# A change to a kernel

A Trainium2 kernel in raw Bass. Each change is traced through the code before it is run; then its result is given, and at the end why.

## The inputs

From the reference program:

~~~python
D_MODEL = 1024
BATCH = 1
SEQ = 128
DEPTH = 4
DEC_BATCH = 1
DEC_SEQ = 256
PAST_LEN = 128
GRID_W = 64
N_MIXERS = 3
N_ATTN_LAYERS = (DEPTH + 2) // 3
N_POOL_LAYERS = (DEPTH + 1) // 3
N_RET_LAYERS = DEPTH // 3
HEAD_DIM = 128
N_HEADS = D_MODEL // HEAD_DIM
N_KV_HEADS = 2
Q_BLOCK = 128
ROPE_THETA = 10000.0
POOL_WINDOWS = (2, 4, 8, 16)
POOL_GROUP = D_MODEL // 4
RET_HEADS = 8
RET_DK = D_MODEL // RET_HEADS
RET_DV = 2 * RET_DK
RET_CHUNK = 128
N_GROUPS = 4
EXPERTS_PER_GROUP = 4
N_EXPERTS = N_GROUPS * EXPERTS_PER_GROUP
D_EXPERT = 256
TOP_K_IN_GROUP = 2
EPS = 1e-6
kernel_name = 'hybrid_diffusion_trunk_step'
~~~

The reference program's inputs, by name, type and shape:

~~~text
x_prompt: float32 [1, 128, 1024]
x_sample: float32 [1, 256, 1024]
cache_k: float32 [1, 2, 128, 2, 128]
cache_v: float32 [1, 2, 128, 2, 128]
state_ret: float32 [1, 1, 2, 8, 128, 256]
c: float32 [1, 1024]
c_ctx: float32 [1024]
norm1: float32 [4, 1024]
norm2: float32 [4, 1024]
w_ada: float32 [4, 1024, 6144]
b_ada: float32 [4, 6144]
attn_w_qkv: float32 [2, 1024, 1536]
attn_q_norm: float32 [2, 128]
attn_k_norm: float32 [2, 128]
attn_w_o: float32 [2, 1024, 1024]
pool_w: float32 [1, 4, 256, 256]
pool_scale: float32 [1, 1024]
ret_w_in: float32 [1, 1024, 6144]
ret_decay_logit: float32 [1, 2, 8]
ret_norm: float32 [1, 2048]
ret_w_out: float32 [1, 2048, 1024]
moe_w_router_g: float32 [4, 1024, 4]
moe_b_router_g: float32 [4, 4]
moe_w_router_e: float32 [4, 1024, 16]
moe_b_router_e: float32 [4, 16]
moe_w_gate: float32 [4, 16, 1024, 256]
moe_w_up: float32 [4, 16, 1024, 256]
moe_w_down: float32 [4, 16, 256, 1024]
norm_f: float32 [1024]
~~~

## The kernel

This version passes the check below. Parts that the changes do not touch are left out, as marked.

~~~python
from contextlib import ExitStack
import numpy as np
D = 1024
KD = D // 128
SEQ, DEC, PAST = 128, 256, 128
TILES = (SEQ + DEC) // 128
T = TILES * 128
COND = (0, 1, 1)
DEPTH = 4
HEADS, KV, HD = 8, 2, 128
NQKV = (HEADS + 2 * KV) * HD
NQK = HEADS + KV
RH, RK, RV = 8, 128, 256
GROUPS, PER = 4, 4
EXPERTS = GROUPS * PER
FE = 256
CAP = 64
SLOTS = 2 * CAP
PAIRS = EXPERTS // 2
SUB = 32
ROWS = PAIRS + 1
QUADS = 6
UNITS = 4 * QUADS
# ... lines 24 to 30 stand in the diff
PW = PAD + SEQ + PAD + PAD + DEC + PAD
POFF = (PAD, 3 * PAD + SEQ, 3 * PAD + SEQ + 128)
WINDOWS = (2, 4, 8, 16)
def shape_constants():
    p = np.arange(128, dtype=np.float32)
    ident = np.eye(128, dtype=np.float32)
    tri = (p[:, None] < p[None, :]).astype(np.float32)
    iota = np.broadcast_to(p, (128, 128))
    sel = (p[:, None] % 32 == np.arange(2)[None, :]).astype(np.float32)
# ... lines 40 to 46 left out
    first = np.broadcast_to(CAP + SUB * np.arange(UNITS, dtype=np.float32), (128, UNITS))
    slot0 = CAP * np.arange(EXPERTS, dtype=np.float32)
    past0 = EXPERTS * CAP - CAP - slot0
    base = np.concatenate([ident, tri, iota, sel, tie, caps, halfpow, quad, steps, lower, first,
# ... lines 51 to 70 left out
def expert_layouts(inputs):
    both = np.stack([np.asarray(inputs["moe_w_" + n]) for n in ("gate", "up")], axis=2)
    both = both.reshape(DEPTH, EXPERTS, 2, 128, 2, KD // 2, FE).transpose(4, 0, 1, 3, 2, 5, 6)
    down = np.asarray(inputs["moe_w_down"]).reshape(DEPTH, EXPERTS, 2, 128, D).transpose(0, 1, 3, 2, 4)
    return {"gate_up_halves": np.ascontiguousarray(both).reshape(2, DEPTH, EXPERTS, 128, KD * FE),
            "down_rows": np.ascontiguousarray(down).reshape(DEPTH, EXPERTS, 128, 2 * D)}
def build_trunk(nc, A, O, depth=DEPTH):
# ... lines 78 to 81 left out
    ds = bass.ds
    PE, V, S, G = nc.tensor, nc.vector, nc.scalar, nc.gpsimd
    size = lambda shape: 4 * int(np.prod(shape))
    top = [-(-nc.sbuf_base // 64) * 64]
    def place(name, shape, dt=F, at=None):
        off = top[0] if at is None else at
        if at is None:
# ... lines 89 to 92 left out
    x = keep("x", [TILES, D])
    ring_at = top[0]
    panel = [keep(f"panel{i}", [KD, 512]) for i in range(4)]
    gu_ring = [place(f"gate_up_weights{i}", [2, 2, KD // 2, FE], at=ring_at + i * size([KD, 512]))[0] for i in range(4)]
    dn_at = top[0]
    dn_ring = [keep(f"down_weights{i}", [2, D]) for i in range(4)]
    dn2_at = dn_at + 2 * size([2, D])
    ada_ring = panel[2:4] + [place("ada_panel_third", [KD, 512], at=dn_at)[0]]
    gate_at = top[0]
    gate_bc = keep("mixer_gate", [2, D])
    tmp_at = top[0]
    tmp = keep("residual_term", [2, 512])
    mraw = keep("ada_raw", [DEPTH, 48, 2])
# ... lines 106 to 109 left out
    cond = keep("cond_columns", [KD, 62])
# ... lines 111 to 113 left out
    mpan = keep("ada_panel_rows", [WIDE])
# ... lines 115 to 155 left out
    (rqkv, rg, rkd, rqf, rqb, rST, rs0, rs1, rso, rof, kret), _ = region(
        ("ret_qkv_sb", [TILES, 512]), ("ret_gate", [TILES, RV]), ("ret_k_decayed", [4, RK]),
        ("ret_q_fwd", [2, 128]), ("ret_q_bwd", [2, 128]), ("ret_scoresT", [TILES, 128]),
        ("ret_state_in", [2, RV]), ("ret_state_mid", [2, RV]), ("ret_state_out", [2, RV]),
        ("ret_o", [TILES, RV]), ("k_ret_sb", [6 * 128 + 2]), start=mix0)
# ... lines 161 to 182 left out
    ident, tri, iota = kb[:, 0:128], kb[:, 128:256], kb[:, 256:384]
    sel = kb[:, 384:386]
# ... lines 185 to 193 left out
    biasT = vT[:, 96:288]
    ps = [nc.alloc_psum_tensor(f"bank{i}", [128, 512], F) for i in range(8)]
    sems = {}
    def sem(name):
        if name not in sems:
            sems[name] = nc.alloc_semaphore(name)
        return sems[name]
    panels = [("ada", 0, 0), ("ada", 0, 1)]
    in_retention = lambda l: l == 2
    FIRST_ADA = 4
    STATIC_ADA = 3 * WIDE_P
    WOVEN = STATIC_ADA - 5
    STACKS = ((0, FIRST_ADA), (FIRST_ADA, WIDE_P), (WIDE_P, 2 * WIDE_P), (2 * WIDE_P, WOVEN), (WOVEN, STATIC_ADA))
# ... lines 207 to 224 left out
    LATE = [i for i in range(4) if i != first_panel["mix", 1] % 2]
    def released(s):
        kind, l, i = panels[s]
        if kind == "ada":
            return sem("ada_product"), l * WIDE_P + i + 1
# ... lines 230 to 248 left out
        CREDIT.update(ret_in_sb=1, ret_gate_sb=1, ret_yT_sb=1, ret_O_ps=1, state_stored=16)
# ... lines 250 to 253 left out
    def atleast(eng, name, n):
        eng.wait_ge(sem(name), n + CREDIT.get(name, 0))
# ... lines 256 to 271 left out
    def load_panel(sp, s, src_of, i=0, per=0):
        dst = panel[s % 2]
# ... lines 274 to 276 left out
    def panel_source(kind, l, i):
        a = l // 3
        if kind == "ada":
            width = WIDE if l < 3 else ADA_N
            return lambda d: [(d[:, :, 0:width], ada_w[l, :, :, ds(i * width, width)])]
# ... lines 282 to 291 left out
    def ret_qkv_source(h):
        return lambda d: [(d[:, :, 0:RK], rin_w[0, :, :, ds(h * RK, RK)]),
                          (d[:, :, RK:2 * RK], rin_w[0, :, :, ds(h * RK + RH * RK, RK)]),
                          (d[:, :, 2 * RK:512], rin_w[0, :, :, ds(h * RV + 2 * RH * RK, RV)])]
    def ret_gate_source(h):
        return lambda d: [(d[:, :, 0:RV], rin_w[0, :, :, ds(h * RV + 2 * RH * RK + RH * RV, RV)])]
    def at_e(w, l, e):
        return w[l, e] if isinstance(e, int) else w[l, ds(e, 1)].rearrange("o p c -> (o p) c")
# ... lines 300 to 304 left out
    def load_down(sp, l, e, slot, landed):
        sp.dma_start(dn_ring[slot][:], at_e(dn_w, l, e).rearrange("p (c n) -> p c n", n=D)).then_inc(sem(landed), 16)
    def load_row(sp, l, q, e0, e1, ready=(None, None)):
        for half in range(2):
            for s, e in enumerate((e0, e1)):
                if half == 0 and ready[s] is not None:
# ... lines 311 to 316 left out
    def _(sp):
        def load_ada(idx):
            l, i = divmod(idx, WIDE_P)
            d, a = panel_source("ada", l, i)(panel[idx] if idx < 2 else ada_ring[(idx - 2) % 3])[0]
            if idx >= 5:
                sp.wait_ge(sem("ada_product"), idx - 2)
            sp.dma_start(d, a).then_inc(sem(f"panel_landed{idx}" if idx < 2 else f"ada_landed{(idx - 2) % 3}"), 48)
        def load_late(idx):
            j = (idx - 2) % 3
            d, a = panel_source("ada", 2, idx - 2 * WIDE_P)(panel[LATE[j]])[0]
            if idx >= WOVEN + 3:
                sp.wait_ge(sem("ada_product"), idx - 2)
            sp.dma_start(d, a).then_inc(sem(f"ada_landed{j}"), 48)
        def load_gates(l):
            sp.wait_ge(sem("gate_rows_stored"), 16 * (l - 1))
            for into, v, name in ((gate_bc, 0, "mixer_gate_landed"), (moe_gate, 1, "moe_gate_landed")):
                sp.dma_start(into[:], gate_rows[v:v + 1].broadcast_to([128, 2, D])).then_inc(sem(name), 16)
        def load_next(s):
            sp.wait_ge(*released(s - 2))
# ... lines 336 to 342 stand in the diff
        sp.dma_start(kb[:], A["k_base"]).then_inc(sem("const_landed"), 16)
        load_ada(0)
        load_ada(1)
# ... lines 346 to 349 left out
        f = first_panel["mix", 0]
# ... lines 351 to 361 left out
        for l in range(depth):
            f = first_panel["mix", l]
# ... lines 364 to 373 left out
            if l % 3 == 2:
                for j in range(2):
                    load_ret_ada(l + 1, j, j)
                load_gates(l)
                with sp.Fori(0, RH - 1) as h:
                    sp.wait_ge(sem("ret_qkv"), h + 1)
# ... lines 380 to 391 stand in the diff
            else:
                if l == 0:
                    free = {(idx - 2) % 3: idx + 1 for idx in range(WOVEN - 3, WOVEN)}
                    load_row(sp, l, 0, 0, 1, ((sem("ada_product"), free[0]), (sem("ada_product"), free[1])))
                    sp.wait_ge(sem("ada_product"), free[2])
                    load_row_down(sp, l, 0, 0, 1)
                elif l == 1:
                    for idx in range(WOVEN, STATIC_ADA):
                        load_late(idx)
                    last_late = {LATE[(idx - 2) % 3]: idx + 1 for idx in range(STATIC_ADA - 3, STATIC_ADA)}
                    load_row(sp, l, 0, 0, 1, tuple((sem("ada_product"), last_late[s]) for s in GU_OF[0]))
# ... lines 403 to 410 left out
            load_row(sp, l, 1, 2, 3, tuple(released(last[s]) if s in last else (sem("ada_product"), STATIC_ADA)
# ... lines 412 to 467 left out
        atleast(sp, "state_stored", 16 * RH)
# ... lines 469 to 478 left out
    def pe_broadcast(bank, v, c, half):
        for q in range(4):
            last = PE.matmul(ps[bank][:, q * 128:(q + 1) * 128],
                             mods[:, v * KD + 4 * half + q, c:c + 1].broadcast_to([128, 128]), ident,
                             start=True, stop=True)
        return last
    def pe_gate_bc(pe, n, v, banks):
# ... lines 486 to 503 stand in the diff
            pe.wait_ge(sem(f"panel_landed{idx}"), 48)
        else:
            pe.wait_ge(sem(f"ada_landed{(idx - 2) % 3}"), 48 * ((idx - 2) // 3 + 1))
        src = panel[idx] if idx < 2 else ada_ring[(idx - 2) % 3] if idx < WOVEN else panel[LATE[(idx - 2) % 3]]
        i, (lo, hi) = [(i, s) for i, s in enumerate(STACKS) if s[0] <= idx < s[1]][0]
        at = 30 - 2 * (idx - lo)
        if idx == lo and i:
            atleast(pe, "ada_mod", i)
        for kk in range(2):
            for g in range(4):
                last = PE.matmul(ps[7][32 * g:32 * g + 32, :], cond[:, 2 * g + kk, at:at + 32], src[:, 2 * g + kk, :],
                                 start=idx == lo and kk == 0, stop=idx == hi - 1 and kk == 1)
        last.then_inc(sem("ada_product"), 1)
    def pe_static_columns(pe, i):
        atleast(pe, "ada_evac", i + 1)
        for c in range(WIDE // 128):
            last = PE.matmul(ps[7][:, 32 * c:32 * c + 32], mpan[:, c * 128:(c + 1) * 128], quad, start=True, stop=True)
        last.then_inc(sem("ada_col"), 1)
    def pe_project(pe, s, t, nk, lhs, bank):
        for k in range(nk):
            last = PE.matmul(ps[bank][:], lhs(k, t), panel[s % 2][:, k, :], start=k == 0, stop=k == nk - 1)
        last.then_inc(sem("proj_done"), 1)
    def pe_attention(pe, l):
        f, a = first_panel["mix", l], l // 3
        def turn(heads, banks):
            for h in heads:
# ... lines 530 to 533 left out
                for t in range(TILES):
                    last = PE.transpose(b[:, t * 128:(t + 1) * 128], qkv[:, t, h * HD:(h + 1) * HD], ident)
                if h >= HEADS:
                    last = PE.transpose(b[:, 384:512], ckv[:, 0, (h - HEADS) * HD:(h - HEADS + 1) * HD], ident)
# ... lines 538 to 632 left out
    def pe_pool(pe, l):
        f = first_panel["mix", l]
# ... lines 635 to 642 left out
        for idx in range(WOVEN, STATIC_ADA):
            pe_static_product(pe, idx)
        for half in range(2):
# ... lines 646 to 650 left out
            for t in range(TILES):
                for g in range(2):
                    for c in range(2):
                        q = 2 * (2 * half + g) + c
                        last = PE.matmul(ps[3 * half + t][:, g * 256:(g + 1) * 256],
                                         uT[:, q, POFF[t]:POFF[t] + 128], panel[f % 2][:, q, 0:256],
                                         start=c == 0, stop=c == 1)
                last.then_inc(sem("proj_done"), 1)
# ... lines 659 to 687 stand in the diff
                                     hT[:, k, t * 128:(t + 1) * 128], panel[(f + 1) % 2][:, k, 0:256],
# ... lines 689 to 695 stand in the diff
                PE.transpose(ps[5][:, t * 128:(t + 1) * 128], rq[:, t, :], ident)
# ... lines 697 to 703 stand in the diff
                                 rqT[:, t * 128:(t + 1) * 128], start=True, stop=True)
            last.then_inc(sem("ret_S_ps"), 1)
            pe.wait_ge(sem("ret_kd"), h + 1)
            for n, t in enumerate((0, 0, 1, 2)):
# ... lines 708 to 714 stand in the diff
            PE.matmul(ps[7][:, 0:256], rST[:, 0, :], rv[:, 0, :], start=True, stop=True)
            PE.matmul(ps[7][:, 256:512], rST[:, 1, :], rv[:, 1, :], start=True, stop=False)
            PE.matmul(ps[7][:, 256:512], rqf[:, 0, :], rs0[:, 0, :], start=False, stop=False)
            PE.matmul(ps[7][:, 256:512], rqb[:, 0, :], rs1[:, 1, :], start=False, stop=True)
            pe.wait_ge(sem("ret_state_out"), h + 1)
# ... lines 720 to 739 stand in the diff
            panel_landed(pe, s)
            for t in range(TILES):
                if (half, part, t) == (1, 1, 2):
                    pe_turn(pe, 2 * l + 1, 0)
                for k in range(8):
                    src = (yTe, yTo)[k % 2]
                    last = PE.matmul(ps[3 * half + t][:], src[:, 4 * part + k // 2, t * 128:(t + 1) * 128],
                                     panel[s % 2][:, k, :], start=part == 0 and k == 0,
                                     stop=part == 1 and k == 7)
                if part == 1:
                    last.then_inc(sem("proj_done"), 1)
            if part == 0:
                last.then_inc(sem("rout_part"), 1)
# ... lines 753 to 764 stand in the diff
        def logits(t):
            pe_hT(pe, n, t)
            for k in range(KD):
# ... lines 768 to 776 left out
        for t in range(TILES):
            for half in range(2):
                for k in range(4):
                    last = PE.transpose(ps[2 * t + half][:, k * 128:(k + 1) * 128],
                                        hT[:, 4 * half + k, t * 128:(t + 1) * 128], ident)
# ... lines 782 to 784 left out
        first = asg[:, 0:1, :].broadcast_to([128, 4, EXPERTS])
        PE.matmul(ps[6][:, 128:144], tri, asg[:, 0, :], start=True, stop=True)
        PE.matmul(ps[6][:, 144:208], ones[:], first, start=True, stop=False)
# ... lines 788 to 796 left out
    def pe_gathered_T(pe, signal):
        for k in range(KD):
            last = PE.transpose(ps[k // 4][:, (k % 4) * 128:(k % 4) * 128 + 128],
                                hgt[:].rearrange("p (c k) -> p k c", k=KD)[:, k, :], ident)
# ... lines 801 to 807 left out
    def pe_act_T(pe, signal):
        for c in range(2):
            last = PE.transpose(ps[3][:, c * 128:c * 128 + 128], act[:, c * 128:(c + 1) * 128], ident)
# ... lines 811 to 829 left out
    def pe_table_T():
        for t in range(TILES):
            last = PE.transpose(ps[4][:, t * 128:(t + 1) * 128], weighted[:, t, :], ident)
# ... lines 833 to 915 left out
    def _(pe):
        pe.wait_ge(sem("vec_landed"), 32)
        pe.wait_ge(sem("const_landed"), 16)
        for a in range(3):
            last = PE.transpose(ps[0][:, a * 96:(a + 1) * 96], vecs[0:96, a, :], ident[0:96, 0:96])
# ... lines 921 to 946 left out
        for half in range(2):
            for q in range(4):
                last = PE.matmul(ps[6 + half][:, q * 128:(q + 1) * 128],
                                 vT[:, 72 + 4 * half + q:73 + 4 * half + q].broadcast_to([128, 128]), ident,
# ... lines 951 to 959 left out
    def _(dve):
        step = Order(dve, "dve_step")
        def finish_mods(l, which):
            for v in which:
                out, raw = mods[:, v * KD:(v + 1) * KD, :], mraw[:, l, v * KD:(v + 1) * KD, :]
                if v in (1, 4):
                    gain = vT[:, (0 if v == 1 else 32) + l * KD:(0 if v == 1 else 32) + (l + 1) * KD]
                    last = V.scalar_tensor_tensor(out, raw, 1.0, gain.unsqueeze(2).broadcast_to([128, KD, 2]), ALU.add, ALU.mult)
                elif v == 2 and l % 3 == 1:
                    last = V.tensor_tensor(out, raw, vT[:, 64:72].unsqueeze(2).broadcast_to([128, KD, 2]), ALU.mult)
# ... lines 970 to 973 left out
        def collect(i):
            lo, hi = STACKS[i]
# ... lines 976 to 978 left out
            atleast(dve, "ada_col", i + 1)
            V.tensor_tensor(mraw[:, l, q, :].rearrange("p (n c) o -> p n c o", c=4),
                            ps[7][:, 0:128].rearrange("p (c n o) -> p n c o", c=4, o=2)[:, 0:n],
# ... lines 982 to 992 stand in the diff
        def diagonal(n, t):
            dve.wait_ge(sem("rstd"), TILES * n + t + 1)
            V.tensor_scalar(diag[:, t, :], ident, rstd[:, t:t + 1], None, ALU.mult).then_inc(sem("diag"), 1)
# ... lines 996 to 1005 left out
        def residual(l):
# ... lines 1007 to 1014 left out
            for m in range(2 * TILES):
# ... lines 1016 to 1019 left out
                elif l:
# ... lines 1021 to 1039 left out
        def attention(l):
# ... lines 1041 to 1045 left out
            for i, (h0, h1) in enumerate(((0, 4), (4, 8), (8, NQK))):
# ... lines 1047 to 1057 left out
                for t in range(TILES):
                    qk3 = qkv[:, t, o].rearrange("p (h d) -> p h d", d=HD)
                    step(V.tensor_tensor(qk3, qk3, rs[:, h0:h1, t:t + 1].broadcast_to([128, nh, HD]), ALU.mult))
                    last = V.tensor_tensor(qk3, qk3, gqk[:, h0 // HEADS, :].unsqueeze(1).broadcast_to([128, nh, HD]), ALU.mult)
# ... lines 1062 to 1079 left out
            def maxima(h):
# ... lines 1081 to 1083 left out
                for u, src in enumerate(units):
                    last = V.tensor_reduce(mx[:, h % 2, u:u + 1], src, AX.X, ALU.max)
# ... lines 1086 to 1103 left out
        def pool(l):
# ... lines 1105 to 1108 left out
            for g, win in enumerate(WINDOWS):
                src = hp[:, 2 * g:2 * g + 2, :]
                bufs, m, lo, hi = (win_a, win_b), 1, 0, PW
                while m < win:
# ... lines 1113 to 1115 left out
                    step(V.tensor_tensor(dst[:, :, lo:hi], src[:, :, lo - a:hi - a], src[:, :, lo + b:hi + b], ALU.add))
                    src, bufs, m = dst, bufs[::-1], 2 * m
                dst = bufs[0][:]
                step(V.tensor_tensor(dst[:, :, PAD:PW - PAD], src[:, :, PAD:PW - PAD],
# ... lines 1120 to 1123 left out
        def decay_tables():
# ... lines 1125 to 1141 left out
            for h in range(RH):
                dve.wait_ge(sem("mask_exp"), 2 * h + 2)
                step(V.tensor_tensor(rMT[:, h, :], rMT[:, h, :], kret[:, 128:256], ALU.mult))
                step(V.tensor_tensor(rof[:, h % 2, 0:128], rof[:, h % 2, 0:128], kret[:, 384:512], ALU.mult))
                V.tensor_tensor(rMT[:, h, :], rMT[:, h, :], rof[:, h % 2, 0:128], ALU.add).then_inc(sem("mask_done"), 1)
        def retention(l):
# ... lines 1148 to 1153 stand in the diff
                V.tensor_copy(rqkv[:, 1, :], ps[1][:]).then_inc(sem("ret_in_sb"), 1)
                atleast(dve, "ret_in_sb", 3 * h + 3)
                for n, (t, d) in enumerate(((0, 0), (0, 1), (1, 0), (2, 1))):
                    last = V.tensor_scalar(rkd[:, n, :], rk[:, t, :], rsm[:, ds(112 + 8 * d + h, 1)], float(RK) ** -0.5,
# ... lines 1158 to 1161 left out
                V.tensor_tensor(rqf[:].rearrange("p t i -> p t i"), ps[5][:, 128:T].rearrange("p (t i) -> p t i", t=2),
                                rdf[:, ds(h, 1), :].broadcast_to([128, 2, 128]), ALU.mult).then_inc(sem("ret_T_sb"), 1)
                V.tensor_tensor(rqb[:], ps[5][:, 128:T].rearrange("p (t i) -> p t i", t=2),
                                rdb[:, ds(h, 1), :].broadcast_to([128, 2, 128]), ALU.mult).then_inc(sem("ret_T_sb"), 1)
                dve.wait_ge(sem("ret_S_ps"), h + 1)
                V.tensor_tensor(rST[:], ps[7][:, 0:T].rearrange("p (t i) -> p t i", t=TILES),
                                rMT[:, ds(h, 1), :].broadcast_to([128, TILES, 128]), ALU.mult).then_inc(sem("ret_S_sb"), 1)
                dve.wait_ge(sem("ret_U_ps"), h + 1)
                dve.wait_ge(sem("state_in"), 16 * h + 16)
# ... lines 1171 to 1177 stand in the diff
                for t in range(TILES):
                    last = V.bn_stats(bst[:, 6 * t:6 * t + 6], outs[t])
                step(last)
                atleast(dve, "ret_gate_sb", h + 1)
                V.tensor_tensor(rg[:], rg[:], rnorm[:, ds(h, 1), :].broadcast_to([128, TILES, RV]), ALU.mult)
# ... lines 1183 to 1186 left out
                    .then_inc(sem("ret_var"), 1)
                dve.wait_ge(sem("ret_rstd"), h + 1)
                for t in range(TILES):
# ... lines 1190 to 1197 stand in the diff
            step(V.tensor_tensor(scratch, scratch, tie.unsqueeze(1).broadcast_to([128, TILES, 4]), ALU.mult))
            step(V.tensor_reduce(scol, scratch, AX.X, ALU.max))
            step(V.tensor_tensor(out, scratch, b(scol), ALU.is_equal))
        scol = rt[:, 424:427]
        def route(l):
# ... lines 1203 to 1209 left out
            b4 = lambda a: a.unsqueeze(2).broadcast_to([128, TILES, 4])
# ... lines 1211 to 1216 left out
            for t in range(TILES):
                last = V.tensor_tensor(prod[:, t], lg[:, t, 4:20].rearrange("p (g e) -> p g e", g=4),
                                       ohg[:, t, :].unsqueeze(2).broadcast_to([128, 4, 4]), ALU.mult)
# ... lines 1220 to 1230 left out
            for t in range(TILES):
                last = V.tensor_tensor(asg[:, t, :].rearrange("p (g e) -> p g e", g=4),
                                       ohg[:, t, :].unsqueeze(2).broadcast_to([128, 4, 4]),
                                       les2[:, t, :].unsqueeze(1).broadcast_to([128, 4, 4]), ALU.mult)
# ... lines 1235 to 1239 left out
            elif l % 3 == 2:
                atleast(dve, "state_stored", 16 * RH)
# ... lines 1242 to 1247 left out
        def units(l):
            nov, incl = rt[:, 144:160], rt[:, 160:176]
            over, nx, ids, first = rt[:, 560:565], rt[:, 566:567], rt[:, 428:428 + UNITS], rt[:, 600:600 + UNITS]
            b = lambda a: a.unsqueeze(1).broadcast_to([128, UNITS, EXPERTS])
            numbers = iota[:, 0:UNITS].unsqueeze(2).broadcast_to([128, UNITS, EXPERTS])
            past = lpart[:, 0:EXPERTS * STEPS].rearrange("p (e k) -> p e k", e=EXPERTS)
            step(V.tensor_tensor(past, counted[:, 48:64].unsqueeze(2).broadcast_to([128, EXPERTS, STEPS]),
                                 steps.unsqueeze(1).broadcast_to([128, EXPERTS, STEPS]), ALU.is_gt))
            step(V.tensor_reduce(nov, past, AX.X, ALU.add))
            sums = lpart[:, 0:EXPERTS * EXPERTS].rearrange("p (a b) -> p a b", a=EXPERTS)
            step(V.tensor_tensor(sums, lower, nov.unsqueeze(1).broadcast_to([128, EXPERTS, EXPERTS]), ALU.mult))
# ... lines 1259 to 1284 left out
        def unit_prompts():
            first, bound = rt[:, 600:600 + UNITS], rt[:, 428:428 + UNITS]
# ... lines 1287 to 1297 left out
        def unit_ranks(t):
            first = rt[:, 600:600 + UNITS]
# ... lines 1300 to 1423 left out
        def more(n, p):
# ... lines 1425 to 1429 left out
            for i in range(4):
                o = slice(SUB * i, SUB * i + SUB)
                V.tensor_tensor(latent[o, ROWS:ROWS + 1], in_sub[o, :], bound[o, ds(4 + 4 * p + i, 1)], ALU.is_ge)                    .then_inc(sem("o_step"), 1)
# ... lines 1433 to 1482 left out
        V.memset(cond[:], 0.0)
# ... lines 1484 to 1489 left out
        for l in range(depth):
# ... lines 1491 to 1497 left out
            elif l % 3 == 1:
# ... lines 1499 to 1516 left out
            for q in range(ROWS):
# ... lines 1518 to 1525 left out
                elif q == 1:
                    token_slots(l)
                    token_gates()
                elif q <= TILES + 1:
                    unit_ranks(q - 2)
# ... lines 1531 to 1537 stand in the diff
    @block.scalar
    def _(act_e):
        e = act_e
        step = Order(e, "act_step")
        def square(n, t):
            if n == 0:
                e.wait_ge(sem("x_landed"), 32)
            elif n % 2 == 0:
                e.wait_ge(sem("moe_added"), TILES * (n // 2 - 1) + t + 1)
            elif t < 2:
# ... lines 1548 to 1550 left out
            squares = sqx[:] if n % 2 == 0 else \
                (kT.rearrange("p g s -> p (g s)"), hp[:, 0:4].rearrange("p k s -> p (k s)"),
                 rqkv[:, 0:2].rearrange("p t n -> p (t n)"))[n // 2 % 3][:, 0:D]
# ... lines 1554 to 1566 left out
        def norm(l, sub):
# ... lines 1568 to 1570 left out
            for what, t in order:
                if what == "e":
                    evacuate(l, sub, t)
                elif n:
                    square(n, t)
        def gate(n, banks):
            into = (gate_bc, moe_gate)[n % 2]
            for c in range(2):
                for half in range(2):
# ... lines 1580 to 1589 stand in the diff
            S.activation(mpan[:], ps[7][:], ACT.Copy).then_inc(sem("ada_evac"), 1)
        def attention(l):
            a = l // 3
# ... lines 1593 to 1597 left out
            def panel_rows(i):
                for t in range(TILES):
                    e.wait_ge(sem("proj_done"), prj_base[l] + 3 * i + t + 1)
                    S.activation(qkv[:, t, i * 512:(i + 1) * 512], ps[(0, 4, 0)[i] + t][:], ACT.Copy).then_inc(sem("qkv_sb"), 1)
# ... lines 1602 to 1609 left out
            for h in range(NQK):
# ... lines 1611 to 1615 left out
                if h < HEADS:
                    S.activation(qT[:, h, :], b[:, 0:T], ACT.Copy).then_inc(sem("qkT_sb"), 1)
                else:
                    S.activation(kT[:, h - HEADS, 0:128], b[:, 0:128], ACT.Copy)
                    S.activation(kT[:, h - HEADS, 128:256], b[:, 384:512], ACT.Copy)
                    S.activation(kT[:, h - HEADS, 256:512], b[:, 128:384], ACT.Copy).then_inc(sem("qkT_sb"), 1)
# ... lines 1622 to 1625 left out
            def soft(h):
# ... lines 1627 to 1631 left out
                for u, (src, lo, hi) in enumerate(units):
                    S.activation(prob[:, h % 2, lo:hi], src, ACT.Exp, bias=stat[:, 6 + 3 * (h % 2) + u:7 + 3 * (h % 2) + u],
                                 scale=float(HD) ** -0.5, accum_out=stat[:, 12 + 3 * (h % 2) + u:13 + 3 * (h % 2) + u])\
                        .then_inc(sem("prob"), 1)
            def probs_T(h):
# ... lines 1637 to 1640 left out
                S.activation(probT[:, h % 2, 0:512], ps[4][:], ACT.Copy).then_inc(sem("probT_sb"), 1)
                e.wait_ge(sem("probT_ps"), 2 * n + 2)
                S.activation(probT[:, h % 2, 512:896], ps[5][:, 0:384], ACT.Copy).then_inc(sem("probT_sb"), 1)
# ... lines 1644 to 1646 left out
            for h in range(HEADS):
# ... lines 1648 to 1652 left out
                S.activation(oT[:, h, :], ps[6][:, 0:T], ACT.Copy).then_inc(sem("oT_sb"), 1)
# ... lines 1654 to 1657 left out
        def retention(l):
            kr = A["k_ret"]
            e.dma_start(kret[:], kr).then_inc(sem("ret_const"), 16)
            e.dma_start(rsm[:, 0:16], A["ret_decay_logit"].rearrange("l a h -> l (a h)").broadcast_to([128, 16])).then_inc(sem("ret_const"), 16)
            e.dma_start(rnorm[:].rearrange("p h v -> p (h v)"), A["ret_norm"].broadcast_to([128, RH * RV])).then_inc(sem("ret_const"), 16)
# ... lines 1663 to 1666 left out
            for h in range(RH):
                if h >= 2:
                    e.wait_ge(sem("mask_done"), h - 1)
                S.activation(rMT[:, h, :], kret[:, 0:128], ACT.Exp, scale=lgc(0, h)).then_inc(sem("mask_exp"), 1)
                S.activation(rof[:, h % 2, 0:128], kret[:, 256:384], ACT.Exp, scale=lgc(1, h)).then_inc(sem("mask_exp"), 1)
                S.activation(rdf[:, h, :], kret[:, 512:640], ACT.Exp, scale=lgc(0, h))
                S.activation(rdb[:, h, :], kret[:, 640:768], ACT.Exp, scale=lgc(1, h))
            S.activation(rsm[:, 112:120], rsm[:, 96:104], ACT.Exp, scale=kret[:, 768:769])
            S.activation(rsm[:, 120:128], rsm[:, 104:112], ACT.Exp, scale=kret[:, 769:770])
            S.activation(rsm[:, 128:144], rsm[:, 96:112], ACT.Exp, scale=128.0).then_inc(sem("mask_exp"), 1)
            st_in, st_out = A["state_ret"], O["new_state_ret"]
            e.wait_ge(sem("mask_done"), RH)
            with e.Fori(0, RH) as h:
                atleast(e, "ret_O_ps", h)
                e.dma_start(rs0[:], st_in[0, 0, :, ds(h, 1)].rearrange("a o k v -> k (a o) v")).then_inc(sem("state_in"), 16)
                e.wait_ge(sem("ret_qkv"), h + 1)
                for t in (0, 2):
                    S.activation(rqkv[:, t, :], ps[t][:], ACT.Copy).then_inc(sem("ret_in_sb"), 1)
                e.wait_ge(sem("ret_gate"), h + 1)
                S.activation(rg[:, 0:2, :], ps[3][:].rearrange("p (t v) -> p t v", t=2), ACT.Silu)
# ... lines 1687 to 1703 stand in the diff
            for m in range(2 * TILES):
                t, half = divmod(m, 2)
                e.wait_ge(sem("h_tokens"), 2 * TILES * l + m + 1)
                S.activation(hhi[:, t, half * 512:half * 512 + 512], ps[m][:], ACT.Copy).then_inc(sem("h_hi"), 1)
            e.wait_ge(sem("route_exp_in"), l + 1)
            S.activation(rt[:, 385:400], rt[:, 370:385], ACT.Exp).then_inc(sem("route_exp"), 1)
        def row_gathered(l, q):
# ... lines 1711 to 1714 left out
            S.activation(hgt[:, 0:512], ps[0][:], ACT.Copy).then_inc(sem("row_hgt_act"), 1)
        def row_turned(l, q):
# ... lines 1717 to 1720 left out
            S.activation(hg[:, q % 2, 0:4, :], ps[0][:].rearrange("p (k s) -> p k s", k=4), ACT.Copy).then_inc(sem("row_hg_act"), 1)
        def row(l, q, passes):
# ... lines 1723 to 1726 left out
            S.activation(silu[:], ps[2][:, 0:FE], ACT.Silu).then_inc(sem("row_silu"), 1)
            if q < PAIRS:
                row_gathered(l, q + 1)
            else:
                e.wait_ge(sem("unit_PT"), l + 1)
                if 1 <= l < depth - 1:
                    S.activation(mpan[0:KD, :], ps[5][0:KD, :], ACT.Copy)
                S.activation(lpart[:], ps[4][:, 0:T], ACT.Copy).then_inc(sem("unit_PT_sb"), 1)
# ... lines 1735 to 1739 left out
            S.activation(actT[:], ps[3][:, 0:256].rearrange("p (c s) -> p c s", c=2), ACT.Copy).then_inc(sem("row_actT_sb"), 1)
            if q == PAIRS:
                if 1 <= l < depth - 1:
                    e.wait_ge(sem("unit_PT_sb"), l + 1)
                    e.dma_start(gate_rows.rearrange("v c (k f) -> k (v c) f", f=128), mpan[0:KD, :].rearrange("p (g f) -> p g f", f=128))\
# ... lines 1745 to 1749 left out
        def more(n, p):
            atleast(e, "o_gather", 2 * n + 2)
            S.activation(hgt[:, 0:512], ps[0][:], ACT.Copy)
            S.activation(hgt[:, 512:1024], ps[1][:], ACT.Copy).then_inc(sem("o_copied"), 1)
            atleast(e, "o_hT", n + 1)
            S.activation(hg[:, 1, 0:4, :], ps[0][:].rearrange("p (k s) -> p k s", k=4), ACT.Copy)
            S.activation(hg[:, 1, 4:8, :], ps[1][:].rearrange("p (k s) -> p k s", k=4), ACT.Copy).then_inc(sem("o_copied"), 1)
            atleast(e, "o_gateup", n + 1)
            S.activation(silu[:], ps[2][:, 0:FE], ACT.Silu).then_inc(sem("o_copied"), 1)
            atleast(e, "o_actT", n + 1)
            S.activation(actT[:], ps[3][:, 0:256].rearrange("p (c s) -> p c s", c=2), ACT.Copy).then_inc(sem("o_copied"), 1)
            atleast(e, "o_PT", n + 1)
            S.activation(hgt[:, 0:T], ps[4][:, 0:T], ACT.Copy).then_inc(sem("o_copied"), 1)
        e.wait_ge(sem("vT_sb"), 1)
        S.activation(cond[:, :, 30], vT[:, 80:88], ACT.Silu)
        S.activation(cond[:, :, 31], vT[:, 88:96], ACT.Silu).then_inc(sem("cond_ready"), 1)
# ... lines 1766 to 1874 left out
~~~

## The check

Each version is built for the chip and then run in the instruction-level simulator with its race detector on. The run must end, and the outputs must be finite and agree with the reference within bounds. A version can fail by a data race, a semaphore race, a deadlock, NaN or inf, wrong values, a read of memory that it has not written, or a refusal by the build. The simulator fills memory that was never written with NaN and refuses most reads of bytes that still belong to an earlier tile. The race detector takes semaphore waits and drains, with what follows from them, as order. Queue order serves between TensorE's matmuls and transposes, except in the row-tile case below; on another engine it does not order a compute instruction's write after an earlier compute instruction's read, whatever the distance. It also counts as data races, when nothing orders them, two engines on one PSUM bank and 32-partition quadrant, reads included; two matmuls from different row tiles of one tiling mode into one bank and quadrant; and two Pool instructions in which different Q7 cores both read or both write the same 16 partitions, the cores being counted from each operand's start partition. A wait on an engine's compute instruction covers its earlier compute instructions. Most reads of SBUF or PSUM bytes last written under another tensor's name are refused, padding included.

## Change 1, to the kernel above

~~~diff
--- before.py
+++ after.py
@@ -24,7 +24,7 @@
 STEPS = (T - CAP + SUB - 1) // SUB
 EPS = 1e-6
 ADA_N = 384
-ADA_P = 6 * D // ADA_N
+ADA_H = ADA_N // 2
 WIDE = 512
 WIDE_P = 6 * D // WIDE
 PAD = 8
@@ -336,7 +336,7 @@
             load_panel(sp, s, panel_source(*panels[s]))
         def load_ret_ada(l, j, i):
             d, a = panel_source("ada", l, i)(panel[2 + j])[0]
-            sp.dma_start(d, a).then_inc(sem(f"ret_ada_landed{j}"), 48)
+            sp.dma_start(d, a).then_inc(sem("ret_ada_landed"), 48)
         sp.dma_start(vecs[0:96, 0, :], A["vectors"]).then_inc(sem("vec_landed"), 16)
         sp.dma_start(vecs[0:96, 1:3, :], A["b_ada"].rearrange("l (c n) -> (l c) n", n=128)
                      .rearrange("(a r) n -> r a n", a=2)).then_inc(sem("vec_landed"), 16)
@@ -380,12 +380,12 @@
                     load_panel(sp, f, ret_qkv_source(h + 1))
                     sp.wait_ge(sem("ret_gate"), h + 1)
                     load_panel(sp, f + 1, ret_gate_source(h + 1))
+                    sp.wait_ge(sem("ada_product"), STATIC_ADA + h + 1)
                     for j in range(2):
-                        sp.wait_ge(sem("ada_product"), STATIC_ADA + 2 * h + j + 1)
                         load_ret_ada(l + 1, j, 2 * h + j + 2)
                 for s in range(f + 2 * RH, f + n):
                     load_next(s)
-                sp.wait_ge(sem("ada_product"), STATIC_ADA + ADA_P)
+                sp.wait_ge(sem("ada_product"), STATIC_ADA + RH)
                 load_row(sp, l, 0, 0, 1)
                 sp.wait_ge(sem("ret_y"), RH)
                 load_row_down(sp, l, 0, 0, 1)
@@ -486,18 +486,22 @@
         for c in range(2):
             for half in range(2):
                 pe_broadcast(banks[2 * c + half], v, c, half).then_inc(sem("gate_ps"), 1)
-    def pe_ada_product(pe, r, src):
-        atleast(pe, "ada_evac", len(STACKS) + r)
-        atleast(pe, "ada_mod", len(STACKS) + r)
-        for kk in range(2):
+    ada_pile = ps[4][:, 256:256 + ADA_H]
+    cond_at = kret[:, 0:KD * 32].rearrange("p (k w) -> p k w", k=KD)
+    def pe_ret_product(pe, ks):
+        for k in ks:
             for g in range(4):
-                last = PE.matmul(ps[4][32 * g:32 * g + 32, 0:ADA_N], cond[:, 2 * g + kk, 30:62],
-                                 src[:, 2 * g + kk, 0:ADA_N], start=kk == 0, stop=kk == 1)
-        last.then_inc(sem("ada_product"), 1)
-    def pe_ada_columns(pe, r):
-        atleast(pe, "ada_evac", len(STACKS) + r + 1)
-        for c in range(ADA_N // 128):
-            last = PE.matmul(ps[4][:, ADA_N + 2 * c:ADA_N + 2 * c + 2], mpan[:, c * 128:(c + 1) * 128], sel, start=True, stop=True)
+                last = PE.matmul(ada_pile[32 * g:32 * g + 32, :], cond_at[:, k, :],
+                                 panel[2 + g // 2][:, k, (g % 2) * ADA_H:(g % 2 + 1) * ADA_H], start=False, stop=False)
+        return last
+    def pe_ret_columns(pe):
+        atleast(pe, "ada_evac", len(STACKS) + 1)
+        rows = ident.rearrange("p (a b r) -> p b a r", a=2, b=2)
+        for b in range(2):
+            PE.matmul(ps[7][:, 64 * b:64 * b + 32], mpan[:, 64 * b:64 * b + 128], rows[:, b, :, 0:2 * RH], start=True, stop=True)
+        for b in range(2):
+            last = PE.matmul(ps[7][64 * b:64 * b + 64, 32:64], mpan[:, 128 * (1 - b):128 * (1 - b) + 64], rows[:, b, :, 0:2 * RH],
+                             start=True, stop=True)
         last.then_inc(sem("ada_col"), 1)
     def pe_static_product(pe, idx):
         if idx < 2:
@@ -659,29 +663,19 @@
         pe_turn(pe, 2 * l + 1, 0)
     def pe_retention(pe, l):
         f = first_panel["mix", l]
-        def ada_steps(h):
-            def product(j):
-                atleast(pe, "ret_gate_sb", h + 1)
-                pe.wait_ge(sem(f"ret_ada_landed{j}"), 48 * h + 48)
-                pe_ada_product(pe, 2 * h + j, panel[2 + j])
-            return product, lambda j: pe_ada_columns(pe, 2 * h + j)
-        def project_qkv(h, between=None):
+        def project_qkv(h, first=False):
             panel_landed(pe, f, h, 2)
             atleast(pe, "ret_in_sb", 3 * h)
             for t in range(TILES):
-                if between is None:
+                if first:
                     pe_hT(pe, 2 * l, t)
-                elif t == 1:
-                    between()
                 for k in range(KD):
                     last = PE.matmul(ps[t][:], hT[:, k, t * 128:(t + 1) * 128], panel[f % 2][:, k, :],
                                      start=k == 0, stop=k == KD - 1)
             last.then_inc(sem("ret_qkv"), 1)
-        def project_gate(h, ada=None):
+        def project_gate(h):
             panel_landed(pe, f + 1, h, 2)
             atleast(pe, "ret_gate_sb", h)
-            if ada is not None:
-                atleast(pe, "ada_mod", ada)
             for t in range(TILES):
                 for k in range(KD):
                     last = PE.matmul(ps[3 + t // 2][:, (t % 2) * 256:(t % 2) * 256 + 256],
@@ -689,7 +683,6 @@
                                      start=k == 0, stop=k == KD - 1)
             last.then_inc(sem("ret_gate"), 1)
         def mix(h):
-            product, columns = ada_steps(h)
             atleast(pe, "ret_in_sb", 3 * h + 3)
             atleast(pe, "ret_yT_sb", 2 * h)
             for t in range(TILES):
@@ -697,7 +690,10 @@
             for t in range(TILES):
                 last = PE.transpose(ps[6][:, t * 128:(t + 1) * 128], rk[:, t, :], ident)
             last.then_inc(sem("ret_T_ps"), 1)
-            product(0)
+            atleast(pe, "ret_gate_sb", h + 1)
+            pe.wait_ge(sem("ret_ada_landed"), 96 * h + 96)
+            pe.wait_ge(sem("ret_cond"), h + 1)
+            pe_ret_product(pe, range(4))
             pe.wait_ge(sem("ret_T_sb"), 4 * h + 4)
             for t in range(TILES):
                 last = PE.matmul(ps[7][:, t * 128:(t + 1) * 128], rkT[:, t * 128:(t + 1) * 128],
@@ -708,7 +704,7 @@
                 last = PE.matmul(ps[5 + n // 2][:, (n % 2) * 256:(n % 2) * 256 + 256], rkd[:, n, :], rv[:, t, :],
                                  start=True, stop=True)
             last.then_inc(sem("ret_U_ps"), 1)
-            columns(0)
+            pe_ret_product(pe, range(4, KD)).then_inc(sem("ada_product"), 1)
             pe.wait_ge(sem("ret_S_sb"), h + 1)
             pe.wait_ge(sem("ret_mid"), h + 1)
             pe.wait_ge(sem("state_in"), 16 * h + 16)
@@ -720,20 +716,21 @@
             PE.matmul(ps[5][:, 0:256], rST[:, 2, :], rv[:, 2, :], start=True, stop=False)
             PE.matmul(ps[5][:, 0:256], rqf[:, 1, :], rs1[:, 0, :], start=False, stop=False)
             PE.matmul(ps[5][:, 0:256], rqb[:, 1, :], rs0[:, 1, :], start=False, stop=True).then_inc(sem("ret_O_ps"), 1)
-            product(1)
         def turn_y(h):
             pe.wait_ge(sem("ret_y"), h + 1)
             for c in range(2):
                 for t in range(TILES):
                     last = PE.transpose(ps[6 - c][:, t * 128:(t + 1) * 128], rof[:, t, c * 128:(c + 1) * 128], ident)
                 last.then_inc(sem("ret_yT_ps"), 1)
-        project_qkv(0)
+        project_qkv(0, True)
         project_gate(0)
+        pe.wait_ge(sem("ret_cond"), 1)
+        PE.matmul(ada_pile, ident, rof[:, 2, 0:ADA_H], start=True, stop=False)
         with pe.Fori(0, RH - 1) as h:
             mix(h)
-            project_qkv(h + 1, lambda: ada_steps(h)[1](1))
+            project_qkv(h + 1)
             turn_y(h)
-            project_gate(h + 1, len(STACKS) + 2 * h + 2)
+            project_gate(h + 1)
         mix(RH - 1)
         def output(half, part):
             s = f + 2 * RH + 2 * half + part
@@ -753,12 +750,12 @@
         atleast(pe, "ret_in_sb", 3 * RH)
         atleast(pe, "ret_yT_sb", 2 * (RH - 1))
         output(0, 0)
-        ada_steps(RH - 1)[1](1)
         turn_y(RH - 1)
         atleast(pe, "ret_yT_sb", 2 * RH)
         output(0, 1)
-        atleast(pe, "ada_mod", len(STACKS) + ADA_P)
+        pe_ret_columns(pe)
         output(1, 0)
+        atleast(pe, "ada_mod", len(STACKS) + 1)
         output(1, 1)
     def pe_route(pe, l):
         n = 2 * l + 1
@@ -982,11 +979,16 @@
                             biasT[:, b].rearrange("p (n c) -> p n c", c=4).unsqueeze(3).broadcast_to([128, n, 4, 2]), ALU.add)\
                 .then_inc(sem("ada_mod"), 1)
             atleast(dve, "ada_mod", i + 1)
-        def ada_mod(l, p):
-            atleast(dve, "ada_col", len(STACKS) + p + 1)
-            V.tensor_tensor(mraw[:, l, ds(3 * p, 3), :], ps[4][:, ADA_N:ADA_N + 6].rearrange("q (c o) -> q c o", c=3),
-                            biasT[:, ds(l * 48 + 3 * p, 3)].unsqueeze(2).broadcast_to([128, 3, 2]), ALU.add)\
-                .then_inc(sem("ada_mod"), 1)
+        def collect_pile(l):
+            i = len(STACKS)
+            atleast(dve, "ada_col", i + 1)
+            for j in range(3):
+                last = V.tensor_tensor(mraw[:, l].rearrange("p (h a j) o -> p j a h o", a=2, j=3)[:, j],
+                                       ps[7][:, 32 * j:32 * j + 32].rearrange("p (a h o) -> p a h o", a=2, o=2),
+                                       biasT[:, 48 * l:48 * l + 48].rearrange("p (h a j) -> p j a h", a=2, j=3)[:, j]
+                                       .unsqueeze(3).broadcast_to([128, 2, RH, 2]), ALU.add)
+            last.then_inc(sem("ada_mod"), 1)
+            atleast(dve, "ada_mod", i + 1)
         def mean_square(n, t):
             dve.wait_ge(sem("ssq"), TILES * n + t + 1)
             V.tensor_scalar(msq[:, t:t + 1], ssq[:, t:t + 1], 1.0 / D, EPS, ALU.mult, ALU.add).then_inc(sem("msq"), 1)
@@ -1148,6 +1150,8 @@
             decay_tables()
             dve.wait_ge(sem("mask_exp"), 2 * RH + 1)
             dve.wait_ge(sem("mask_done"), RH)
+            V.memset(rof[:, 2, 0:ADA_H], 0.0)
+            V.tensor_copy(cond_at, cond[:, :, 30:62]).then_inc(sem("ret_cond"), 1)
             with dve.Fori(0, RH) as h:
                 step.enter(h, 5)
                 dve.wait_ge(sem("ret_qkv"), h + 1)
@@ -1171,7 +1175,6 @@
                 V.scalar_tensor_tensor(rs1[:, 0, :], rs0[:, 0, :], rsm[:, ds(128 + h, 1)], ps[6][:, 0:256], ALU.mult, ALU.add)
                 V.scalar_tensor_tensor(rs1[:, 1, :], rs0[:, 1, :], rsm[:, ds(136 + h, 1)], ps[6][:, 256:512], ALU.mult, ALU.add)\
                     .then_inc(sem("ret_mid"), 1)
-                ada_mod(l + 1, 2 * h)
                 atleast(dve, "ret_O_ps", h + 1)
                 outs = (ps[7][:, 0:256], ps[7][:, 256:512], ps[5][:, 0:256])
                 bst, agg = rsm[:, 144:162], rsm[:, 164:170]
@@ -1190,8 +1193,10 @@
                     step(V.tensor_scalar(rof[:, t, :], outs[t], agg[:, 2 * t:2 * t + 1], rsm[:, 176 + t:177 + t],
                                          ALU.subtract, ALU.mult))
                 V.tensor_tensor(rof[:], rof[:], rg[:], ALU.mult).then_inc(sem("ret_y"), 1)
-                ada_mod(l + 1, 2 * h + 1)
+                dve.wait_ge(sem("ada_product"), STATIC_ADA + h + 1)
+                V.tensor_copy(cond_at, cond[:, :, ds(28 - 2 * h, 32)]).then_inc(sem("ret_cond"), 1)
             step.leave(RH)
+            collect_pile(l + 1)
         def pick(out, vals, mx, scratch):
             b = lambda a: a.unsqueeze(2).broadcast_to([128, TILES, 4])
             step(V.tensor_tensor(scratch, vals, b(mx), ALU.is_equal))
@@ -1531,7 +1536,7 @@
                 elif q == TILES + 2:
                     unit_prompts()
                 elif q == PAIRS - 1 and l + 1 < depth:
-                    atleast(dve, "ada_mod", (3, 5, len(STACKS) + ADA_P)[l])
+                    atleast(dve, "ada_mod", (3, 5, len(STACKS) + 1)[l])
                     finish_mods(l + 1, range(6))
             more_quads(dve, more, passes, l)
             tail(l)
@@ -1580,10 +1585,9 @@
                     e.wait_ge(sem("gate_ps"), 4 * n + 2 * c + half + 1)
                     S.activation(into[:, c, half * 512:half * 512 + 512], ps[banks[2 * c + half]][:], ACT.Copy)\
                         .then_inc(sem("gate_bc"), 1)
-        def ada_copy(r):
-            e.wait_ge(sem("ada_product"), STATIC_ADA + r + 1)
-            atleast(e, "ada_col", len(STACKS) + r)
-            S.activation(mpan[:, 0:ADA_N], ps[4][:, 0:ADA_N], ACT.Copy).then_inc(sem("ada_evac"), 1)
+        def pile_copy():
+            e.wait_ge(sem("ada_product"), STATIC_ADA + RH)
+            S.activation(mpan[:, 0:ADA_H], ada_pile, ACT.Copy).then_inc(sem("ada_evac"), 1)
         def stack_copy(i):
             e.wait_ge(sem("ada_product"), STACKS[i][1])
             atleast(e, "ada_col", i)
@@ -1687,17 +1691,16 @@
                 S.activation(rg[:, 2, :], ps[4][:, 0:256], ACT.Silu).then_inc(sem("ret_gate_sb"), 1)
                 e.wait_ge(sem("ret_T_ps"), h + 1)
                 S.activation(rkT[:], ps[6][:, 0:T], ACT.Copy).then_inc(sem("ret_T_sb"), 1)
-                ada_copy(2 * h)
                 e.wait_ge(sem("ret_U_ps"), h + 1)
                 atleast(e, "state_stored", 16 * h)
                 S.activation(rso[:], ps[5][:].rearrange("p (a v) -> p a v", a=2), ACT.Copy).then_inc(sem("ret_state_out"), 1)
                 e.wait_ge(sem("ret_state_out"), h + 1)
                 e.dma_start(st_out[0, 0, :, ds(h, 1)].rearrange("a o k v -> k (a o) v"), rso[:]).then_inc(sem("state_stored"), 16)
-                ada_copy(2 * h + 1)
                 for c in range(2):
                     e.wait_ge(sem("ret_yT_ps"), 2 * h + c + 1)
                     S.activation((yTe, yTo)[c][:, ds(h, 1), :].rearrange("p o t -> p (o t)"), ps[6 - c][:, 0:T], ACT.Copy)\
                         .then_inc(sem("ret_yT_sb"), 1)
+            pile_copy()
         def route(l):
             if l % 3 == 2:
                 atleast(e, "state_stored", 16 * RH)
~~~

### Trace

1. The diff in order.
- Constants: `ADA_P` (16) goes, `ADA_H` = 192 comes.
- `load_ret_ada`: both panels now count on one semaphore, `ret_ada_landed`.
- sp loop: one wait per head, `ada_product` at `STATIC_ADA + h + 1`. The final wait becomes `STATIC_ADA + RH`.
- PE helpers: `ada_pile` = `ps[4][:, 256:448]`, `cond_at` = `kret[:, 0:256]`, `pe_ret_product` (start and stop both False), `pe_ret_columns` into `ps[7]`.
- `pe_retention`: the per-step ada products and columns go. A zero matmul opens the pile after `project_gate(0)`, and each `mix` makes two half products.
- Tail of `pe_retention`: columns after `output(0, 1)`, and an `ada_mod` wait before `output(1, 1)`.
- DVE: `collect_pile`, a memset of `rof[:, 2, 0:192]`, copies of the cond window into `cond_at`, semaphore `ret_cond`.
- DVE finish wait: `len(STACKS) + 1` for layer 2.
- ACT: `pile_copy` once after the loop replaces `ada_copy` twice per head.

2. Panel loads. Each DMA adds 48, two per head, so 96 per head. PE waits `96 * h + 96`: 96, 384 for h=3, 768 for h=7. Can the count be met by later DMAs? The pair for h+1 is issued only after `ada_product` reaches `STATIC_ADA + h + 1`, which the last product matmul of head h gives. That product follows the wait, so the full count always means both panels of head h. The sp loop runs h=0..6 and loads indices 2..15, with 0 and 1 loaded before it: 16 panels of 384.

3. The cond windows. Before the loop `cond[:, :, 30:62]` is copied: nonzero columns 30 and 31 land in rows 0 and 1. After head 0 the start is 28, so rows 2 and 3; after head 6 it is 16, so rows 14 and 15; after head 7 it is 14, inside the 62 columns, and unused. The rewrite of `cond_at` waits for `ada_product`, whose matmul is the last reader. The product of head h waits `ret_cond` at h+1. Both directions are closed.

4. Who else uses `kret[:, 0:256]`? ACT's mask exponentials read 0:128 and the decay tables on DVE read 128:256. The copy follows `dve.wait_ge(sem("mask_exp"), 2 * RH + 1)` and `dve.wait_ge(sem("mask_done"), RH)`, which cover both. The memset of `rof[:, 2]` precedes the copy that signals `ret_cond`, so the zero matmul's wait covers it. DVE rewrites `rof[:, 2]` only after `ret_O_ps`, signalled by a PE instruction after the zero matmul.

5. Bank 4 at the opening. The gate writes `ps[3 + t // 2]`, so t=2 lands in `ps[4][:, 0:256]`, and its last matmul signals `ret_gate` = 1. ACT at h=0 then runs `e.wait_ge(sem("ret_gate"), h + 1)`, Silu of `ps[3]`, and `S.activation(rg[:, 2, :], ps[4][:, 0:256], ACT.Silu)`. Meanwhile PE runs:
`pe.wait_ge(sem("ret_cond"), 1)`
`PE.matmul(ada_pile, ident, rof[:, 2, 0:ADA_H], start=True, stop=False)`
which writes bank 4 in all four quadrants. Does a wait separate the two?

6. ACT to PE: the read signals `ret_gate_sb`. PE's first wait for that count is `atleast(pe, "ret_gate_sb", h + 1)` in `mix`, after the zero matmul. The wait in `project_gate(0)` is for h=0's starting count and comes before the read. `ret_cond` comes from DVE, whose copy waits only on mask semaphores; those ACT signals precede ACT's head loop. So PE does not wait for the Silu.

7. PE to ACT: `ret_gate` = 1 is given by the matmul before the zero matmul, so ACT's wait covers earlier PE work and not the later one. `ret_qkv` is earlier still. Neither order exists. The columns are disjoint (0:256 against 256:448), but the Trainium skill's page on PSUM says TensorE writes and ScalarE accesses collide per bank and 32-partition quadrant, whatever the columns. The check counts this as a data race.

8. Products inside `mix`: they follow `ret_gate_sb` h+1, so ACT is off bank 4, and no DVE access touches that bank. `project_gate(h + 1)` comes later on PE with the same wait. Only the opening matmul stands outside.

9. Does the pile survive between heads? `project_gate(h + 1)` starts `ps[4][:, 0:256]` with `start=k == 0` over 128 partitions. By the Trainium skill's PSUM page, such a start clears the written bits of the whole 2 KiB bank in the quadrants written, columns 256:448 included. The data stays, but the next product, with `start=False`, overwrites at its first k. For head 1 that puts head 0's rows 0 and 1 to zero, since those window columns are zero; k=1..7 then add onto that. After head 7 only rows 14 and 15 hold a product. Layer 3's modulation becomes wrong for seven of eight heads' panels: finite but wrong.

10. Tail. `pile_copy` waits `STATIC_ADA + 8` and reads bank 4; the next PE write there is `output(1, 0)`, after `pe_ret_columns` waits `ada_evac`. `ps[7]` was last read by DVE's head 7, before `ret_y` = 8, which `turn_y(RH - 1)` waits for. The mpan slices end at column 192, the width written. Output partitions start at 0 and 64, 64 rows each, which fits column tiles. DVE's `collect_pile` waits `ada_col`, and PE waits `ada_mod` before `output(1, 1)` and its `pe_turn`.

11. Deadlock: head h's product needs `ret_cond` h+1. Head 0's comes before the loop, and each later one follows DVE's `ret_y` and `ada_product` of the previous head, both reachable on PE. No cycle appears.

12. Weighing. Two faults stand. The bank 4 conflict between the zero matmul and ACT's Silu of head 0 has no order in either direction and is met at the start of retention. The cleared bits come later, with `project_gate(h + 1)` of the first trip. The forecast is a data race first, with wrong values behind it.

Verdict before the run: it fails with a data race (chance of passing: 3 in 100).

### Result

The version failed with a data race.

~~~text
PsumBankConflict: PSUM bank conflict (core 0): Activation READ(bank4) and the earlier PE WRITE(bank4) both use PSUM bank 4, partitions 0-31, and nothing orders them: the earlier instruction is PE instruction #1860 and engine Activation is only synchronized with PE instructions through #1859.
Prior Instruction I-5582 :  PE Matmult wait:S[ret_cond]>=1 out=[dt.float32@bank4_set+256:[[512, 128], [1, 192]]] in=[dt.float32@ret_o_122_set+512:[[768, 128], [1, 192]], dt.float32@const_base_67_set:[[783, 128], [1, 128]]] start_tensor_calc=True stop_tensor_calc=False tile_size=(128, 128) tile_position=(0, 0) 
Current Instruction I-11945 : ACT Activation out=[dt.float32@ret_gate_114_set+512:[[768, 128], [1, 256]]] in=[dt.float32@bank4_set:[[512, 128], [1, 256]], 0, 1, 0] func=ActivationFunctionType.Silu  update:S[ret_gate_sb]++1
~~~

## Trying a fix

Steps 5 to 7 found it: PE #1860 is the zero matmul, ACT's head-0 Silu knows PE only through #1859, and both use bank 4. Step 9's cleared bits need the same cure: bank 4 for the pile alone, with the third gate tile in bank 7, idle until the scores.

~~~diff
--- before.py
+++ after.py
@@ -679,5 +679,5 @@
             for t in range(TILES):
                 for k in range(KD):
-                    last = PE.matmul(ps[3 + t // 2][:, (t % 2) * 256:(t % 2) * 256 + 256],
+                    last = PE.matmul(ps[(3, 3, 7)[t]][:, (t % 2) * 256:(t % 2) * 256 + 256],
                                      hT[:, k, t * 128:(t + 1) * 128], panel[(f + 1) % 2][:, k, 0:256],
                                      start=k == 0, stop=k == KD - 1)
@@ -1689,5 +1689,5 @@
                 e.wait_ge(sem("ret_gate"), h + 1)
                 S.activation(rg[:, 0:2, :], ps[3][:].rearrange("p (t v) -> p t v", t=2), ACT.Silu)
-                S.activation(rg[:, 2, :], ps[4][:, 0:256], ACT.Silu).then_inc(sem("ret_gate_sb"), 1)
+                S.activation(rg[:, 2, :], ps[7][:, 0:256], ACT.Silu).then_inc(sem("ret_gate_sb"), 1)
                 e.wait_ge(sem("ret_T_ps"), h + 1)
                 S.activation(rkT[:], ps[6][:, 0:T], ACT.Copy).then_inc(sem("ret_T_sb"), 1)
~~~

Bank 4 then sees only the opening matmul and the products until `pile_copy`, so its bits and sums last. In bank 7, `turn_y` waits `ret_y` before the next gate, and `mix` waits `ret_gate_sb` before the scores, so both neighbours are ordered. The new risk is head 0: bank 7 is written earlier than before, and its previous readers stand in left-out lines, though the tile evacuations before `project_gate(0)` likely cover them. Chance of passing: 84 in 100.

The patched version stopped with an error in the simulator.

~~~text
RuntimeError: Attempt to read from psum tensor bank4 but that data is in the middle of an accumulation group. 
~~~

### A second try, on top of the first

The bank 4 conflict is gone, and a fault that it hid now shows; the first patch fell short of it. The message names a read of bank4 in the middle of an accumulation group. Bank 4's only reader is now `pile_copy`, which waits for `ada_product` at `STATIC_ADA + RH`. The change opens the pile with `start=True, stop=False` over 128 partitions, and `pe_ret_product` passes `start=False, stop=False` in all eight heads, so no matmul ever closes it. The repair can supply one stop over the opener's region before the last `ada_product`. A zero matmul does it: `cond[:, :, 0:24]` is 8 × 24 = 192 columns that `V.memset(cond[:], 0.0)` cleared and the later writes, at 30 and 31, miss. Adding zeros through `ident` keeps the sums. The groups in bank 7 already close.

~~~diff
--- before.py
+++ after.py
@@ -683,5 +683,5 @@
                                      start=k == 0, stop=k == KD - 1)
             last.then_inc(sem("ret_gate"), 1)
-        def mix(h):
+        def mix(h, close=False):
             atleast(pe, "ret_in_sb", 3 * h + 3)
             atleast(pe, "ret_yT_sb", 2 * h)
@@ -705,5 +705,8 @@
                                  start=True, stop=True)
             last.then_inc(sem("ret_U_ps"), 1)
-            pe_ret_product(pe, range(4, KD)).then_inc(sem("ada_product"), 1)
+            last = pe_ret_product(pe, range(4, KD))
+            if close:
+                last = PE.matmul(ada_pile, ident, cond[:, :, 0:24], start=False, stop=True)
+            last.then_inc(sem("ada_product"), 1)
             pe.wait_ge(sem("ret_S_sb"), h + 1)
             pe.wait_ge(sem("ret_mid"), h + 1)
@@ -732,5 +735,5 @@
             turn_y(h)
             project_gate(h + 1)
-        mix(RH - 1)
+        mix(RH - 1, True)
         def output(half, part):
             s = f + 2 * RH + 2 * half + part
~~~

The closing matmul covers the opener's 128 partitions and 192 columns and carries the last signal, so `pile_copy` reads a finished group; the count of `ada_product` stays eight. A product of three-dimensional moving data into a flat output already stands in the routing code. What remains untested is the tail: the columns, `collect_pile` and layer 3's values, whose index arithmetic agrees on paper with 48 chunks of three per panel. Chance of passing: 83 in 100.

The patched version passed the check.

The run confirms the patch with both tries together: no race, no refused read, outputs within bounds; it was not run on a chip. It cures the bank 4 race and gives up no part of the change, at the price of one closing matmul. "Bank 4's only reader is now `pile_copy`" holds only from the opening matmul to `pile_copy`: ACT's row code copies `ps[4][:, 0:T]` too. That earlier readers of bank 7 are covered was a guess at left-out lines.

## Why change 1 failed

The rule that decides the first fault, stated by the check and by the Trainium skill's PSUM page, is that two engines on one bank and quadrant need an order, whatever the columns. Before the change, `pe_ada_product` ran in `mix` after `atleast(pe, "ret_gate_sb", h + 1)`, and the next gate projection waited on `ada_mod`.

The second fault has its own rule, which the run shows: the simulator refuses a read of PSUM data whose accumulation group is open. The older `stop=kk == 1` closed a group in every product. On a chip, by the same page, that flag has no observable effect, so this refusal belongs to the check, and the closing matmul only quiets it.

A chip could be harmed by the first fault when the accesses overlap (not run): the page reports error 1004 and wrong data read.

The trace in hindsight. Steps 5 to 7 decided the first fault, and the message confirms them. Recounted: 96, 384 and 768 for the panels, window starts 28, 16 and 14, and mpan ending at column 192 all hold.

Step 9's fault, gate starts clearing the pile's written bits, rests on the PSUM page and was not run. The patched version does not have it, since inside the head loop only the pile uses bank 4.

Step 10 followed `pile_copy` to bank 4 and missed that no matmul closes the group it reads. Step 12 therefore counted two faults where there were three. The result does not settle step 11's claim of no deadlock for the failing version.

To carry over. When an accumulation runs in a PSUM bank and quadrant that another engine reads or writes, find the waits that order its matmuls, the opening one included, against that access, even with disjoint columns. Then check that no other matmul with `start=True` hits that bank and quadrant before the sum's last matmul and, for the check, that a matmul with `stop=True` closes the group before it is read.
